# A change to a kernel

A Trainium2 kernel in raw Bass. Each change is traced through the code before it is run; then its result is given, and at the end why.

## The inputs

From the reference program:

~~~python
D_MODEL = 1024
BATCH = 1
SEQ = 256
DEPTH = 2
HEAD_DIM = 64
MLA_HEADS = 6
MLA_NOPE = 64
MLA_ROPE = 32
MLA_V = 64
MLA_QK = MLA_NOPE + MLA_ROPE
Q_LORA = 256
KV_LORA = 128
SWA_HEADS = 6
SWA_KV_HEADS = 2
SWA_GROUP = SWA_HEADS // SWA_KV_HEADS
WINDOW = 128
SB_HEADS = 4
BLOCK = 128
NUM_BUCKETS = 32
MAX_DISTANCE = 128
D_FF = 2816
ROPE_THETA = 10000.0
EPS = 1e-6
MLA_WIDTH = MLA_HEADS * MLA_V
SWA_WIDTH = SWA_HEADS * HEAD_DIM
SB_WIDTH = SB_HEADS * HEAD_DIM
D_MIX = MLA_WIDTH + SWA_WIDTH + SB_WIDTH
IN_SIZES = (Q_LORA, KV_LORA, MLA_ROPE,
            SWA_HEADS * HEAD_DIM, SWA_KV_HEADS * HEAD_DIM, SWA_KV_HEADS * HEAD_DIM,
            3 * SB_HEADS * HEAD_DIM)
D_IN = Q_LORA + KV_LORA + MLA_ROPE + (SWA_HEADS + 2 * SWA_KV_HEADS) * HEAD_DIM + 3 * SB_HEADS * HEAD_DIM
RET_HEADS = D_MODEL // 128
RET_QK_DIM = 64
RET_V_DIM = 128
RET_QK = RET_HEADS * RET_QK_DIM
RET_V = RET_HEADS * RET_V_DIM
CHUNK = 128
ROPE_BASE = 10000.0
POOL_WINDOWS = (2, 4, 8, 16)
def setup_inputs(seed=0):
    out = dict(first_inputs(seed))
    for name, value in second_inputs(seed + 1).items():
        if name != "x":
            out[name + "_2"] = value
    return out
def setup_inputs(seed=0):
    import zlib
    import numpy as np
    out = dict(_drawn_inputs(seed))
    spreads = {}
    factors = {'q_a_norm': 4.73,
     'mla_q_norm': 5.117,
     'mla_k_norm': 5.285,
     'swa_q_norm': 4.613,
     'swa_k_norm': 5.065,
     'sinks': 8.0,
     'b_ada_2': 4.198,
     'norm1_2': 8.0,
     'pool_scale_2': 3.045,
     'norm2_2': 7.736,
     'final_norm_2': 2.843}
    for name, (base, spread) in spreads.items():
        noise = np.random.default_rng([zlib.crc32(name.encode()), seed]).standard_normal(out[name].shape)
        drawn = base * np.exp(spread * noise) if base else spread * noise
        out[name] = __import__('jax').numpy.asarray(drawn.astype(out[name].dtype))
    for name, factor in factors.items():
        out[name] = (out[name] * factor).astype(out[name].dtype)
    return out
~~~

## The kernel

This version passes the check below. Parts that the changes do not touch are left out, as marked.

~~~python
from contextlib import ExitStack
import math
import numpy as np
import concourse.bass as bass
from concourse import mybir
F32 = mybir.dt.float32
F32R = mybir.dt.float32r
I32 = mybir.dt.int32
BF16 = mybir.dt.bfloat16
ALU = mybir.AluOpType
ACT = mybir.ActivationFunctionType
AX = mybir.AxisListType.X
# ... lines 13 to 20 left out
MH, MQK, MNOPE, MROPE, MV = 6, 96, 64, 32, 64
QL, KVL = 256, 128
WH, WKV, HD = 6, 2, 64
# ... lines 24 to 42 left out
PARTS = 7
# ... lines 44 to 51 left out
N_MOD = 30
# ... lines 53 to 101 left out
A_S = 3072
# ... lines 103 to 124 left out
def constants():
    c = np.zeros((P, C_END), np.float32)
    i = np.arange(P)
    row, col = i[:, None], i[None, :]
# ... lines 129 to 175 left out
X_BY_DVE = (0, 1, 5, 7)
X_AT = ((6, 0), (7, 0), (4, 0), (4, 256), (6, 0), (7, 0), (4, 0), (5, 0))
X_BY_ACT_FIRST = tuple(range(8))
X_BY_DVE_FIRST = tuple(range(8))
X_FIRST = (0, 4, 1, 5, 2, 6, 3, 7)
X_AT_FIRST = [((1, P * i), (0, P * i)) for i in range(4)]
X_TURNED = (1, 2, 4, 4, 5, 6, 7, 8)
# ... lines 183 to 191 left out
S_MIX, S_NSQ, S_GC = 60, 66, 82
# ... lines 193 to 197 left out
def need(eng, sem, value):
    if not isinstance(value, int) or value > 0:
        eng.wait_ge(sem, value)
def build(nc, A, out):
    with ExitStack() as ctx:
# ... lines 203 to 205 left out
        def S(name):
            if name not in sems:
                sems[name] = ctx.enter_context(nc.semaphore(name))
            return sems[name]
# ... lines 210 to 213 left out
        hhi, hlo = hx[:, 0], hx[:, 1]
# ... lines 215 to 218 left out
        bias = sb("window_bias", [P, WH, 384])
        modacc = sb("mod_acc", [P, 2, D])
        cond_row = modacc[:, 0, :]
        modc = sb("mod_cols", [P, 8 * N_MOD])
# ... lines 223 to 229 left out
        sclA = sb("scale_cols", [P, 8])
# ... lines 231 to 243 left out
        bank = [two_banks[i // 2][:, i % 2, :] for i in range(8)]
        GB = (4, 5)
        ATB, MB = 6, 7
# ... lines 247 to 312 left out
        for blk in range(2):
            for l in range(DEPTH):
                m0 = MOD_FIRST[2 * blk + l]
                if blk == 0:
                    phases.append(("ffn", n, dict(f=2 * l, gu=A["w_ffn1_gu"][l], down=A["w_ffn1_down"][l], g=V_NORMG + 24 * l, mod=m0, half=0.5)))
                    n += UNITS_FFN
                    phases.append(("mid1", n, dict(l=l, g=V_NORMG + 24 * l + 8, mod=m0 + 3)))
                    n += UNITS_MID1
                    phases.append(("ffn", n, dict(f=2 * l + 1, gu=A["w_ffn2_gu"][l], down=A["w_ffn2_down"][l], g=V_NORMG + 24 * l + 16, mod=m0 + 6, half=0.5)))
                    n += UNITS_FFN
                else:
                    phases.append(("mid2", n, dict(l=l, g=V_N1 + 8 * l, mod=m0, at=mid2_units(n, l))))
                    n += UNITS_MID2 + (8 if l == 1 else 0)
                    phases.append(("ffn", n, dict(f=4 + l, gu=A["w_ffn_in_2"][l], down=A["w_ffn_out_2"][l], g=V_N2 + 8 * l, mod=m0 + 3, half=1.0)))
# ... lines 327 to 351 left out
        def mod_rows(m):
            name, layer, col = mod_source(m // 8)
# ... lines 354 to 356 left out
            return A[name][layer][col + k * P:col + (k + 1) * P, :]
        def x_group(g, i):
            t, j = divmod(X_FIRST[g] if i == 0 else g, 4)
            return hf[:, (i + g) % 4, :].rearrange("p (k n) -> p k n", k=2), (slice(2 * j, 2 * j + 2), slice(P * t, P * (t + 1)))
        def x_block(pair, k, first):
            if first:
                return X_AT_FIRST[X_FIRST.index(pair) % 4][k]
            if pair == 0 and k == 1:
                return 5, 256
            b, c0 = X_AT[pair]
            return b, c0 + P * k
        def x_chunk(g, i, k, first):
            b, c0 = x_block(X_FIRST[g] if first else g, k, first)
            return hf[:, (i + g) % 4, P * k:P * (k + 1)], bank[b][:, c0:c0 + P]
        def x_turned(g):
            return 4 if g < 4 else 8
        def x_is_scaled(eng, k, g):
            if k == 1:
                if g in X_BY_ACT_FIRST:
                    eng.wait_ge(S("scaled_by_act"), X_BY_ACT_FIRST.index(g) + 1)
                if g in X_BY_DVE_FIRST:
                    eng.wait_ge(S("scaled_by_dve"), X_BY_DVE_FIRST.index(g) + 1)
                return
            if g in X_BY_ACT:
                eng.wait_ge(S("scaled_by_act"), 5 * (k - 1) + X_BY_ACT.index(g) + 4)
            if g in X_BY_DVE:
                eng.wait_ge(S("scaled_by_dve"), 4 * (k - 1) + X_BY_DVE.index(g) + 5)
# ... lines 384 to 396 left out
        def mod_load(eng, m):
# ... lines 398 to 400 left out
            else:
                need(eng, S("mod_used"), taken(was + 1))
# ... lines 403 to 544 left out
        def _(pool):
            def gate_bcast(k):
# ... lines 547 to 549 left out
                need(pool, S("x_done"), X_DONE * (k - 1))
# ... lines 551 to 594 left out
            for k, (kind, _, a) in enumerate(phases, 1):
                if kind == "ffn":
                    need(pool, S("x_done"), X_DONE * (k - 1))
# ... lines 598 to 646 left out
        def _(act):
# ... lines 648 to 652 left out
            def hi_static(n, width):
                slot = n % RING
                raw_wait(act, n)
                need(act, S("mm_done"), n - PARTS + 1)
                nc.scalar.activation(whi[:, n % PARTS, 0:width], raw[:, slot, 0:width], ACT.Copy).then_inc(S("hi_done"), credit(n))
# ... lines 658 to 663 left out
            nc.scalar.activation(table_col[:, :], stat[:, S_EPS:S_EPS + 1], ACT.Sqrt)
            tr, turned = [0], [0]
            def squares(k, t, h):
                if k == 1:
                    act.wait_ge(S("x_loaded"), 16)
                elif (t, h) == (1, 0):
                    act.wait_ge(S("x_late"), k - 1)
                else:
                    act.wait_ge(S("x_done"), X_DONE * (k - 2) + (1, 2, 0, 3)[2 * t + h])
                c = slice(512 * h, 512 * (h + 1))
                at = stat[:, 2 * t + h:2 * t + h + 1]
                then(nc.scalar.activation(xn[:, t, c], x[:, t, c], ACT.Square, scale=D ** -0.5, accum_out=at))
                if h == 0:
                    then(nc.scalar.activation(at, at, ACT.Identity, bias=stat[:, S_EPS:S_EPS + 1]))
            def root(k, t):
                nc.scalar.activation(stat[:, 4 + t:5 + t], stat[:, 2 * t + 1:2 * t + 2], ACT.Sqrt, bias=stat[:, 2 * t:2 * t + 1])\
                    .then_inc(S("rms_ready"), 1)
                act.wait_ge(S("rstd_ready"), 2 * (k - 1) + t + 1)
            def scale_x(t, c0, c1, sem):
                nc.scalar.activation(xn[:, t, c0:c1], x[:, t, c0:c1], ACT.Copy, scale=stat[:, 6 + t:7 + t]).then_inc(S(sem), 1)
            def x_scaled(a, g, first=False, parts=(0, 1)):
                act.wait_ge(S("tr_ready"), turned[0] + (x_turned(g) if first else X_TURNED[g]))
                need(act, S("hlo_done"), tr[0] + g - 3)
                for k in parts:
                    c = 2 * ((X_FIRST[g] if first else g) % 4) + k
                    to, src = x_chunk(g, tr[0], k, first)
                    ins = nc.scalar.activation(to, src, ACT.Identity, scale=sclA[:, c:c + 1], bias=modc[:, 8 * a["mod"] + c:8 * a["mod"] + c + 1])
                ins.then_inc(S("scaled_by_act"), 1)
            def x_hi(g):
# ... lines 693 to 703 stand in the diff
            def norm_stage(k, after):
                squares(k, 0, 0)
                squares(k, 0, 1)
                root(k, 0)
                for c0, c1 in ((0, 256), (512, 1024)):
                    scale_x(0, c0, c1, "xn0_ready")
                if after is not None:
                    split_block0(after)
                if k == 1:
                    squares(k, 1, 0)
                squares(k, 1, 1)
                if k > 1:
                    act.wait_ge(S("x_done"), X_DONE * (k - 2) + 4)
                root(k, 1)
                scale_x(1, 512, 1024, "xn1b_ready")
                if after is not None:
# ... lines 720 to 727 stand in the diff
                x_scaled(after[2], 3)
                x_hi(3)
            def split_block1(after):
                x_scaled(after[2], 4)
                x_hi(4)
                x_hi(5)
                x_scaled(after[2], 6)
                x_hi(6)
                x_hi(7)
                x_split_done()
            def split_groups(chunks, scale=None, products=None, banks=TRB, tiles=None):
                for c in range(0, chunks, 2):
                    if products is None:
                        turned[0] += 1
                        act.wait_ge(S("tr_ready"), turned[0])
                    else:
                        act.wait_ge(S("mm_done"), products + c // 2)
                    w = min(2, chunks - c)
                    to, src = parts_at(tiles or hT_tiles(hhi, 0), c, w), bank[banks[c // 2]][:, 0:SEQ * w]
                    if scale is None:
                        ins = nc.scalar.activation(to, src, ACT.Copy)
                    else:
                        for k in range(w):
                            part = slice(SEQ * k, SEQ * (k + 1))
                            ins = nc.scalar.activation(to[:, part], src[:, part], ACT.Copy, scale=scale[:, c + k:c + k + 1])
                    ins.then_inc(S("hhi_done"), 1)
                    tr[0] += 1
            ffn_n, x_n, o_n, mid1_n, mid2_n = [0], [0], [0], [0], [0]
            def gate_rows(half, b=MB):
                x_n[0] += 1
                act.wait_ge(S("gate_turned"), x_n[0])
                need(act, S("gate_written"), 16 * (x_n[0] - 1))
                nc.scalar.activation(gate_r[:, :], bank[b][0:8, 256:384], ACT.Copy, scale=half).then_inc(S("gate_copied"), 1)
# ... lines 761 to 769 left out
            def first_phase(a):
# ... lines 771 to 773 left out
                x_scaled(a, 0, True, (1,))
                x_scaled(a, 1, True, (1,))
                x_hi(0)
                x_hi(1)
                x_scaled(a, 2, True, (1,))
                x_hi(2)
                hi_static(RING + 1, SLOT)
                x_scaled(a, 3, True, (1,))
# ... lines 782 to 786 left out
                x_scaled(a, 4, True, (1,))
                x_hi(4)
                hi_static(RING + 4, SLOT)
                x_scaled(a, 5, True, (1,))
                x_hi(5)
                hi_static(RING + 5, SLOT)
                for g in (6, 7):
                    x_scaled(a, g, True, (1,))
# ... lines 795 to 797 left out
            for kind, n0, a in phases:
                o_n[0] += 1
                if o_n[0] > 1:
                    norm_stage(o_n[0], (kind, n0, a))
                else:
                    first_phase(a)
                if kind == "ffn":
# ... lines 805 to 807 left out
                    def silu(j, end):
                        act.wait_ge(S("mm_done"), end)
                        need(act, S("act_ready"), rows_made + j)
                        for t in range(NT):
                            nc.scalar.activation(sg_t[:, t, :], bank[gu_banks(j)[t]][:, 0:256], ACT.Silu).then_inc(S("silu_done"), 1)
                    def act_hi(j, used, b=ATB):
                        act.wait_ge(S("actT_ready"), rows_made + j + 1)
                        act.wait_ge(S("mm_done"), used)
                        nc.scalar.activation(ahi[:, j % 2].rearrange("p k n -> p (k n)"), bank[b][:, :], ACT.Copy)\
                            .then_inc(S("ahi_done"), 1)
                    def cross(b, j, end):
                        act.wait_ge(S("mm_done"), end)
                        need(act, S("half_by_dve"), made_half(f, b, j, "sum") - 4)
                        nc.scalar.activation(cross_t[:, j], half_banks(j)[:, :, 256:512], ACT.Copy).then_inc(S("half_by_act"), 1)
# ... lines 822 to 824 left out
                    def half_hi(b, j):
                        act.wait_ge(S("half_by_dve"), made_half(f, b, j, "made"))
                        nc.scalar.activation(ahi[:, b % 2, j, :], sum_t[:, j, 0], ACT.Copy).then_inc(S("ahi_done" if j else "half_by_act"), 1)
# ... lines 828 to 836 left out
                    if f in loads_cond:
                        act.wait_ge(S("cond_loaded"), 16 * (loads_cond.index(f) + 1))
# ... lines 839 to 883 left out
                elif kind == "mid1":
# ... lines 885 to 887 left out
                    def take(c0, c1, b, end):
                        act.wait_ge(S("mm_done"), end)
                        nc.scalar.activation(proj[:, 0, c0:c1], bank[b][:, 0:c1 - c0], ACT.Copy).then_inc(S("strip_copied0"), 1)
# ... lines 891 to 898 left out
                    for t in range(NT):
                        for c0, c1, st in ((0, QL, 8 + t), (QL, O_KPE, 10 + t), (O_KPE, O_WQ, 28 + t)):
                            ins = nc.scalar.activation(ar(at, c1 - c0), proj[:, t, c0:c1], ACT.Square, accum_out=stat[:, st:st + 1])
                            at += c1 - c0
# ... lines 903 to 905 left out
                    for c in range(3):
                        act.wait_ge(S("latT_ready"), 2 * m + 1 + c // 2)
                        src, to, _ = latent(c)
                        ins = nc.scalar.activation(to, src, ACT.Copy, scale=latg[:, c:c + 1])
# ... lines 910 to 917 left out
                    for u in range(2):
                        ins = nc.scalar.activation(qk1[:, 0, 3 * u:3 * u + 3, :].rearrange("p h n -> p (h n)"), bank[2 * u][:, 0:288], ACT.Copy)
# ... lines 920 to 926 left out
                    for u in range(2):
                        ins = nc.scalar.activation(kv[:, 0, 3 * u:3 * u + 3, :].rearrange("p h n -> p (h n)"), bank[4 + 2 * u][:, 0:384], ACT.Copy)
                    ins.then_inc(S("up_copied"), 1)
                    for j in range(2):
                        act.wait_ge(S("sbT_ready"), 2 * m + j + 1)
                        nc.scalar.activation(pairT[:, 5 + 2 * j:7 + 2 * j, :].rearrange("p h n -> p (h n)"), bank[j][:, :], ACT.Copy)\
# ... lines 933 to 943 left out
                    nc.scalar.activation(part_hi[:, 768:1024], con[:, C_TRI:C_TRI + 256], ACT.Copy)
# ... lines 945 to 950 left out
                    def stick_hi(h):
# ... lines 952 to 954 left out
                        nc.scalar.activation(stick_part(part_hi, h), sb_u(h), ACT.Copy).then_inc(S("soft_ready"), 1)
# ... lines 956 to 973 left out
                    def qk_copy(g):
                        act.wait_ge(S("qkT_ready"), 6 * m + g + 1)
                        to, src = qk_turned(g)
                        scale = stat[0:MQK, S_GC + l:S_GC + l + 1] if g < 3 else 1.0
                        nc.scalar.activation(to, src, ACT.Copy, scale=scale).then_inc(S("qkT_copied_act"), 1)
# ... lines 979 to 988 left out
                    def out_hi(g):
                        act.wait_ge(S("outT_ready"), 5 * m + g + 1)
                        for i in range(len(OUT_GROUPS[g][0])):
                            c, src = out_part(g, i)
                            ins = nc.scalar.activation(hhi[:, c, :], src, ACT.Copy, scale=vec[:, V_ON + 8 * l + c:V_ON + 8 * l + c + 1])
                        ins.then_inc(S("out_hi"), 1)
                    def copy_probs(h):
# ... lines 996 to 998 left out
                        nc.scalar.activation(pt_t[:, h % 2, :], bank[2 + h % 2][:, 0:384], ACT.Copy).then_inc(S("pt_copied"), 1)
                    for h in range(12):
# ... lines 1001 to 1003 left out
                        for b, (c0, c1) in enumerate(((0, P), (P, 3 * P))):
                            ins = nc.scalar.activation(sc_t[:, r, c0:c1], sc_t[:, r, c0:c1], ACT.Exp, scale=-1.0,
                                                       bias=nmax[:, 2 * h + b:2 * h + b + 1], accum_out=rsum[:, 2 * h + b:2 * h + b + 1])
# ... lines 1007 to 1009 left out
                        if h == 2:
                            act.wait_ge(S("sb_pv_done"), SH * (m + 1))
                            nc.scalar.activation(mix[:, 0, 768:1024], bank[6][:, 0:256], ACT.Copy).then_inc(S("sb_copied"), 1)
# ... lines 1013 to 1036 left out
                    nc.scalar.activation(mix[:, 0, 384:768], mix[:, 0, 384:768], ACT.Copy, scale=stat[:, S_MIX + 4:S_MIX + 5])\
# ... lines 1038 to 1045 left out
                else:
# ... lines 1047 to 1049 left out
                    def strip(s):
# ... lines 1051 to 1062 left out
                        else:
                            dst = {0: qk2[:, 0, 0:512], 1: qk2[:, 0, 512:1024], 2: v2[:, 0, 0:512], 3: v2[:, 0, 512:1024], 6: p2[:, 0, :]}[s]
                            nc.scalar.activation(dst, b[:, :], ACT.Copy).then_inc(S("strip2_copied0"), 1)
# ... lines 1066 to 1070 left out
                    for s in range(8):
# ... lines 1072 to 1076 left out
                        if s == 4:
                            for g in (1, 3):
                                act.wait_ge(S("qkT2_ready"), 4 * m + g + 1)
                                nc.scalar.activation(qkT2[:, 2 * g:2 * g + 2, :].rearrange("p h n -> p (h n)"), bank[6 + g % 2][:, :], ACT.Copy)\
# ... lines 1081 to 1098 left out
                    split_groups(4, banks=TRB[2:4], tiles=hT_tiles(hhi, 4))
                    for g in range(2):
                        act.wait_ge(S("pool_ready"), 2 * m + g + 1)
                        nc.scalar.activation(pool_parts(whi, at(48), g), bank[6 + g][:, :], ACT.Copy)\
# ... lines 1103 to 1113 left out
                    split_groups(4, banks=TRB_MERGED[2:4], tiles=hT_tiles(hhi, 4))
# ... lines 1115 to 1117 left out
            last = o_n[0] + 1
            def scale_first(h):
                c = slice(512 * h, 512 * (h + 1))
                act.wait_ge(S("out_ready"), h + 1)
                nc.scalar.activation(modw[0][:, c], modw[0][:, c], ACT.Copy, scale=stat[:, 6:7]).then_inc(S("xn0_ready"), 1)
            def last_squares(i, c0, c1, at):
                act.wait_ge(S("x_done"), X_DONE * (last - 2) + 3 + i)
                return nc.scalar.activation(xn[:, 1, c0:c1], x[:, 1, c0:c1], ACT.Square, scale=D ** -0.5, accum_out=stat[:, at:at + 1])
# ... lines 1126 to 1134 left out
            nc.scalar.activation(stat[:, 5:6], stat[:, 3:4], ACT.Sqrt, bias=stat[:, LAST_SUM + 1:LAST_SUM + 2]).then_inc(S("rms_ready"), 1)
            act.wait_ge(S("out_ready"), 3)
            act.wait_ge(S("rstd_ready"), 2 * (last - 1) + 3)
            then(nc.scalar.activation(last_x[:, 512:D], last_x[:, 512:D], ACT.Copy, scale=stat[:, 7:8]))
            act.dma_start(out[0, P:SEQ, 512:D], last_x[:, 512:D]).then_inc(S("out_stored"), 16)
        @block.vector
        def _(dve):
# ... lines 1142 to 1153 left out
            for q in (1, 2, 5):
                r0, r1 = BIAS_ROWS[q]
                c = P * (q // 2) + 64 * (q % 2)
                V.memset(bias[P - r1:P - r0, :, c:c + 64], 0.0)
# ... lines 1158 to 1183 left out
            def bias_reach(q):
# ... lines 1185 to 1188 left out
                q0, kb, c0 = (0, P, P)[q // 2], (0, 0, 1)[q // 2], 16 * (q % 2)
                r0, r1 = BIAS_ROWS[q]
                V.tensor_tensor(reached[REACHED_AT[q]][:, :, r0:r1], posf_q[:, q0 + r0:q0 + r1].unsqueeze(1).broadcast_to([P, 16, r1 - r0]),
                                posf_k[:, kb, c0:c0 + 16].unsqueeze(2).broadcast_to([P, 16, r1 - r0]), ALU.is_ge).then_inc(S("reached"), 1)
# ... lines 1193 to 1214 left out
            tr, turned = [0], [0]
            cnt = {}
            def rope(tiles, cos, sin, heads, half, sem):
# ... lines 1218 to 1230 left out
                ins.then_inc(S(sem), 1)
# ... lines 1232 to 1243 left out
            def x_scale1(k):
                dve.wait_ge(S("rstd_ready"), 2 * k)
                for c0 in (0, 256):
                    V.tensor_scalar(xn[:, 1, c0:c0 + 256], x[:, 1, c0:c0 + 256], stat[:, 7:8], None, ALU.mult).then_inc(S("xn1a_ready"), 1)
            def x_scaled(a, g, parts=(0, 1), first=False):
                dve.wait_ge(S("tr_ready"), turned[0] + (x_turned(g) if first else X_TURNED[g]))
                need(dve, S("hlo_done"), tr[0] + g - 3)
                for k in parts:
                    c = 2 * ((X_FIRST[g] if first else g) % 4) + k
                    to, src = x_chunk(g, tr[0], k, first)
                    ins = V.tensor_scalar(to, src, sclA[:, c:c + 1], modc[:, 8 * a["mod"] + c:8 * a["mod"] + c + 1], ALU.mult, ALU.add)
                    if k == parts[-1]:
                        ins.then_inc(S("scaled_by_dve"), 1)
            def x_low(g):
                src, at = x_group(g, tr[0])
                x_is_scaled(dve, scales[0], g)
                dve.wait_ge(S("hhi_done"), tr[0] + g + 1)
                V.tensor_tensor(hlo[:, at[0], at[1]], src, hhi[:, at[0], at[1]].bitcast(F32), ALU.subtract).then_inc(S("hlo_done"), 1)
# ... lines 1262 to 1264 left out
            def split_groups(chunks, scale=None, by_pe=True, banks=TRB, tiles=(None, None)):
                for c in range(0, chunks, 2):
# ... lines 1267 to 1269 left out
                    dve.wait_ge(S("hhi_done"), tr[0] + 1)
# ... lines 1271 to 1276 left out
                    ins.then_inc(S("hlo_done"), 1)
# ... lines 1278 to 1285 left out
                V.tensor_tensor(xn[:, t, c], bank[2 * t + h][:, :], gate_b[:, c], ALU.mult).then_inc(S("x_gated"), 1)
# ... lines 1287 to 1366 left out
            def scale_cols(a):
# ... lines 1368 to 1372 left out
                V.scalar_tensor_tensor(sclA[:, :], sc, 1.0, vec[:, a["g"]:a["g"] + 8], ALU.add, ALU.mult).then_inc(S("scale_ready"), 1)
# ... lines 1374 to 1404 left out
            for kind, n0, a in phases:
# ... lines 1406 to 1435 left out
                after = phases[phase[0]] if phase[0] < len(phases) else None
                if kind == "ffn":
# ... lines 1438 to 1471 left out
                    if f in loads_cond and f > 0:
                        dve.wait_ge(S("cond_row_ready"), loads_cond.index(f) + 1)
# ... lines 1474 to 1540 left out
                elif kind == "mid1":
# ... lines 1542 to 1544 left out
                    def take(c0, c1, b, end):
                        dve.wait_ge(S("mm_done"), end)
                        V.tensor_copy(proj[:, 1, c0:c1], bank[b][:, 0:c1 - c0]).then_inc(S("strip_copied1"), 1)
# ... lines 1548 to 1585 left out
                    turn = ar(A_S, 768).rearrange("p (b t h n) -> p b t h n", b=2, t=NT, h=MH)
# ... lines 1587 to 1591 left out
                    V.tensor_tensor(qr[:, :, :, 16:32], turn[:, 1, :, :, 0:16], turn[:, 1, :, :, 16:32], ALU.add).then_inc(S("heads_normed"), 1)
# ... lines 1593 to 1640 left out
                    def out_lo(g):
                        dve.wait_ge(S("out_hi"), 5 * m + g + 1)
                        for i in range(len(OUT_GROUPS[g][0])):
                            c, src = out_part(g, i)
                            ins = V.scalar_tensor_tensor(hlo[:, c, :], src, vec[:, V_ON + 8 * l + c:V_ON + 8 * l + c + 1],
                                                         hhi[:, c, :].bitcast(F32), ALU.mult, ALU.subtract)
# ... lines 1647 to 1669 left out
                    for h in range(12):
# ... lines 1671 to 1675 left out
                        mask = con[:, C_MASKC:C_MASKC + 384] if h < MH else bias[:, h - MH, :]
# ... lines 1677 to 1679 left out
                        for b, (c0, c1) in enumerate(((0, P), (P, 3 * P))):
                            scale = stat[:, S_NSQ + MH * b + h:S_NSQ + MH * b + h + 1] if h < MH else -(HD ** -0.5)
                            ins = V.tensor_tensor_reduce(sc_t[:, r, c0:c1], bank[r][:, c0:c1], mask[:, c0:c1], scale, least,
# ... lines 1683 to 1707 left out
                        if h in (3, 6, 7):
                            lo_static(n0 + 20 + (3, 6, 7).index(h), SLOT)
# ... lines 1710 to 1751 left out
                    boundary(phase[0], end, after, 2 if kind == "ffn" else 0)
                else:
# ... lines 1754 to 1823 left out
                    split_groups(4, banks=TRB[2:4], tiles=[hT_tiles(w, 4) for w in (hhi, hlo)])
# ... lines 1825 to 1848 left out
                    for h in range(2):
# ... lines 1850 to 1863 left out
                        split_groups(KD // 2, banks=TRB_MERGED[2 * h:2 * h + 2], tiles=[(a[:, 0], a[:, 1]) if h == 0 else hT_tiles(w, 4) for a, w in ((ahi, hhi), (alo, hlo))])
# ... lines 1865 to 1868 left out
                    boundary(phase[0], end, after, 2 if kind == "ffn" else 0)
        @block.tensor
        def _(pe):
            T = nc.tensor
            def products(o, c, t, wh, wl, start, stop, hi_=hhi, lo_=hlo):
                sh, sl = hi_[:, c, P * t:P * (t + 1)], lo_[:, c, P * t:P * (t + 1)]
                T.matmul(o, sh, wh, start=start, stop=False)
                T.matmul(o, sh, wl, start=False, stop=False)
                return T.matmul(o, sl, wh, start=False, stop=stop)
            def strip_unit(slot, ready, u, last, banks, width, hi_=hhi, lo_=hlo, done=1):
                pe.wait_ge(S("hi_done"), ready)
                for i, src in enumerate((hi_, lo_)):
# ... lines 1881 to 1893 left out
            def rows_unit(slot, ready, c, first, last, hi_, lo_, first_bank=0, act=None):
                pe.wait_ge(S("hi_done"), ready)
                for i, src in enumerate((hi_, lo_)):
# ... lines 1897 to 1908 left out
            def last_three(n, rows, ready=None):
                def part(u, t, h, stop=False):
                    c, hi_, lo_ = rows[u]
                    wh = whi[:, (n + u) % PARTS, 512 * h:512 * (h + 1)]
                    wl = wlo[:, (n + u) % PARTS, 512 * h:512 * (h + 1)]
                    return products(bank[2 * t + h][:, :], c, t, wh, wl, False, stop, hi_, lo_)
# ... lines 1915 to 1936 left out
                o, tok = bank[3][:, :], slice(P, 2 * P)
                wh, wl = (w[:, (n + 2) % PARTS, 512:1024] for w in (whi, wlo))
                T.matmul(o, hi_[:, c, tok], wh, start=False, stop=False)
                if ph[0] < len(phases):
                    x_turn(0, (0,), ph[0] + 1)
                T.matmul(o, hi_[:, c, tok], wl, start=False, stop=False)
                if ph[0] < len(phases):
                    x_turn(0, (1,), ph[0] + 1)
                T.matmul(o, lo_[:, c, tok], wh, start=False, stop=True).then_inc(S("mm_done"), 3)
            def mod_unit(m):
                chunk, k = m // 8, m % 8
                mod_wait(pe, m)
                parts = mod_tile(m).rearrange("p (k r j) -> p r k j", r=4, j=32)
                for r in range(4):
                    ins = T.matmul(bank[sum_bank(chunk)][32 * r:32 * (r + 1), 0:256], silc[:, k:k + 1].broadcast_to([P, 32]), parts[:, r],
# ... lines 1952 to 1959 left out
            def bias_pass(q):
                pe.wait_ge(S("reached"), q + 1)
                need(pe, S("bias_taken"), q)
# ... lines 1963 to 1971 left out
            tr = [0]
            def transposes(src, chunks, banks=TRB, halves=None, first=0):
                for c in range(first, chunks, 2):
# ... lines 1975 to 1980 left out
                    ins.then_inc(S("tr_ready"), 1)
                    tr[0] += 1
            def hT_ready(c):
                pe.wait_ge(S("hlo_done"), tr[0] - KD // 2 + c // 2 + 1)
            def gate_turn(chunk, b=MB):
                chunk_is_ready(pe, chunk)
                T.transpose(bank[b][0:8, 256:384], modc[:, 8 * chunk:8 * chunk + 8], ident).then_inc(S("gate_turned"), 1)
            ph, ffn_n, mid1_n, mid2_n = [0], [0], [0], [0]
            pe.wait_ge(S("constants_set"), 2)
            def x_turn(t, pairs, k):
                for j in pairs:
# ... lines 1992 to 1999 left out
                    for i in range(2):
                        c = 2 * j + i
                        b, c0 = x_block(4 * t + j, i, k == 1)
                        ins = T.transpose(bank[b][:, c0:c0 + P], xn[:, t, P * c:P * (c + 1)], ident)
                    ins.then_inc(S("tr_ready"), 1)
            def opening_unit(n, banks, u):
                slot = n % PARTS
                pe.wait_ge(S("hi_done"), n + 1)
                for src, sem in ((hhi, "hhi_done"), (hlo, "hlo_done")):
                    for t in range(NT):
                        pe.wait_ge(S(sem), tr[0] + 2 * u + t + 1)
                        for c in range(2):
                            T.matmul(bank[banks[t]][:, :], src[:, 2 * u + c, P * t:P * (t + 1)], whi[:, slot, 512 * c:512 * (c + 1)],
                                     start=sem == "hhi_done" and u == 0 and c == 0, stop=False)
                pe.wait_ge(S("lo_done"), n + 1)
                for t in range(NT):
                    for c in range(2):
                        ins = T.matmul(bank[banks[t]][:, :], hhi[:, 2 * u + c, P * t:P * (t + 1)], wlo[:, slot, 512 * c:512 * (c + 1)],
                                       start=False, stop=u == 3 and c == 1)
                ins.then_inc(S("mm_done"), 1)
            def opening(n):
# ... lines 2021 to 2027 left out
                pe.wait_ge(S("const_loaded"), 16)
                x_turn(0, (0, 1), 1)
                mod_unit(5)
                mod_unit(6)
                mod_unit(7)
                x_turn(1, (0, 1), 1)
                bias_pass(2)
                keep_warm(WARM[0], 2)
                for u in range(4):
                    b, k = FIRST_UNITS[u]
                    if u == 2:
                        pe.wait_ge(S("bias_taken"), BIAS_WHOLE)
                        for m in range(8, 12):
                            mod_unit(m)
                        pe.wait_ge(S("scaled_by_dve"), 4)
                        pe.wait_ge(S("scaled_by_act"), 4)
                        x_turn(0, (2, 3), 1)
                        x_turn(1, (2, 3), 1)
                    if u == 3:
                        for m in range(12, 16):
                            mod_unit(m)
                    opening_unit(n + u, strips[b], k)
            def first_strip(n, banks, k):
                for g in range(X_GROUPS):
                    t, u = divmod(X_FIRST[g] if k == 1 else g, 4)
                    if t == 0:
                        pe.wait_ge(S("lo_done"), n + u + 1)
                    o, tok = bank[banks[t]][:, :], slice(P * t, P * (t + 1))
                    wh = [whi[:, (n + u) % PARTS, 512 * c:512 * (c + 1)] for c in range(2)]
# ... lines 2057 to 2069 stand in the diff
                        T.matmul(o, hhi[:, 2 * u + c, tok], wl[c], start=False, stop=False)
                    if turns:
                        x_turn(1, (1,), k)
                    pe.wait_ge(S("hlo_done"), tr[0] + g + 1)
                    for c in range(2):
                        ins = T.matmul(o, hlo[:, 2 * u + c, tok], wh[c], start=False, stop=u == 3 and c == 1)
                    if t == 1:
                        ins.then_inc(S("mm_done"), 1)
                    if k > 1 and t == 0 and u == 3:
                        x_turn(1, (2, 3), k)
                tr[0] += X_GROUPS
            for kind, n0, a in phases:
                ph[0] += 1
                strip_banks = gu_banks(0) if kind == "ffn" else (0, 1)
                if ph[0] == 1:
                    pe.wait_ge(S("cond_ready"), 1)
                    opening(n0)
                else:
                    x_turn(0, (2, 3), ph[0])
                    first_strip(n0, strip_banks, ph[0])
                if kind == "ffn":
                    f = ffn_n[0]
                    ffn_n[0] += 1
                    def gate_up(c, u0, u1):
                        for u in range(u0, u1):
                            strip_unit((c + u) % PARTS, c + u + 1, u, u == 3, GB, 512)
                    rows_made = made_by_rows(f)
                    def turned_unit(n, j, q):
                        pe.wait_ge(S("hi_done"), n + 1)
# ... lines 2099 to 2103 left out
                        for kind in (1, 0):
                            for k in range(4):
                                ins = T.matmul(half_banks(j)[:, kind, 256:512], wlo[:, n % PARTS, 256 * k + P * kind:256 * k + P * (kind + 1)], hhi[:, 4 * q + k, :],
# ... lines 2107 to 2113 left out
                    def turn(j, b=ATB):
# ... lines 2115 to 2119 left out
                    for b in range(1, FIRST_TURNED[f]):
                        c = n0 + 4 + 6 * (b - 1)
                        if b == GATE_TURN:
                            gate_turn(a["mod"] + 2)
                        if b == 1:
                            for u in range(4, 8):
                                s, k = FIRST_UNITS[u]
                                opening_unit(n0 + u, gu_banks(s), k)
                                if u == 6:
                                    turn(0)
                                if u > 4:
                                    bias_part(u - 5)
                            tr[0] += X_GROUPS
# ... lines 2133 to 2141 left out
                        turn(b - 1)
# ... lines 2143 to 2149 left out
                    for b in range(FIRST_TURNED[f], STRIPS):
                        c = n0 + 4 + 6 * (b - 1)
                        for j in range(2):
# ... lines 2153 to 2161 left out
                            if b == GATE_TURN and j == 0:
                                pe.wait_ge(S("half_by_dve"), made_half(f, b - 1, 1, "sum"))
                                gate_turn(a["mod"] + 2)
                            if b == FIRST_TURNED[f] > 1 and j == 0:
                                turn(b - 1, 6)
                            turned_unit(c + 2 * j + 1, j, 1)
                            if b == 1 and j == 0:
                                turn(0, 0)
# ... lines 2170 to 2173 left out
                elif kind == "mid1":
# ... lines 2175 to 2190 left out
                    gate_turn(a["mod"] + 2, 5)
# ... lines 2192 to 2267 left out
                    def pv(h, probs, sem):
# ... lines 2269 to 2273 left out
                        T.matmul(bank[b + 1][:, c], probs[:, 2 * P:3 * P], v[1], start=False, stop=True).then_inc(S(sem), 1)
# ... lines 2275 to 2277 left out
                    def win_turn(j, b):
                        sources = [[proj[:, t, O_WQ + P * q:O_WQ + P * (q + 1)] for t in range(NT)] for q in range(3)]
                        sources += [[kdup[:, t, q].rearrange("p r n -> p (r n)") for t in range(NT)] for q in range(WKV)]
                        for i, src in enumerate(sources[2 * j:2 * j + 2]):
# ... lines 2282 to 2290 left out
                    def out_quarter(t, h):
                        for u in range(2):
                            n = n0 + 20 + u
                            pe.wait_ge(S("lo_done"), n + 1)
                            wh = whi[:, n % PARTS, 512 * h:512 * (h + 1)]
                            wl = wlo[:, n % PARTS, 512 * h:512 * (h + 1)]
                            ins = products(bank[2 * t + h][:, :], OUT_ROWS[u], t, wh, wl, u == 0, False)
# ... lines 2298 to 2361 left out
                    rows_unit(n % PARTS, n + 1, OUT_ROWS[2], False, False, hhi, hlo)
# ... lines 2363 to 2365 left out
                    for u in range(3, 5):
                        n = n0 + 20 + u
                        pe.wait_ge(S("out_lo"), 5 * m + (2, 3)[u - 3])
                        rows_unit(n % PARTS, n + 1, OUT_ROWS[u], False, False, hhi, hlo)
                    pe.wait_ge(S("out_lo"), 5 * m + 4)
                    last_three(n0 + 25, [(c, hhi, hlo) for c in OUT_ROWS[5:8]], ("out_lo", "out_lo", 5 * (m + 1)))
                else:
# ... lines 2373 to 2375 left out
                    def copied(s):
                        pe.wait_ge(S("strip2_copied0"), 11 * m + s + 1)
                        if s in by_dve:
                            pe.wait_ge(S("strip2_copied1"), 5 * m + by_dve.index(s) + 1)
# ... lines 2380 to 2387 left out
                    gate_turn(a["mod"] + 2)
# ... lines 2389 to 2451 left out
                    ret_groups = tr[0]
                    pe.wait_ge(S("hlo_done"), ret_groups - 2)
                    for g in range(4):
                        b, c0 = bank[6 + g // 2], 256 * (g % 2)
                        w = con2[:, C2_POOL + 384 * g:C2_POOL + 384 * (g + 1)]
                        s0, s1 = (p2[:, t, P * g:P * (g + 1)] for t in range(NT))
                        T.matmul(b[:, c0:c0 + P], s0, w[:, 0:P], start=True, stop=True)
                        T.matmul(b[:, c0 + P:c0 + 2 * P], s0, w[:, P:2 * P], start=True, stop=False)
                        ins = T.matmul(b[:, c0 + P:c0 + 2 * P], s1, w[:, 2 * P:3 * P], start=False, stop=True)
# ... lines 2461 to 2463 left out
                    def ret_units(k0, k1, n):
                        for k in range(k0, k1):
                            pe.wait_ge(S("hlo_done"), ret_groups - KD // 2 + k // 2 + 1)
                            rows_unit((n + k) % PARTS, n + k + 1, k, k == 0, k == 7, *(aT if k < 4 else (hhi, hlo)))
                    ret_units(0, 4, at(44))
                    pe.wait_ge(S("plo_done"), 2 * (m + 1))
                    for u in range(2):
                        n = at(48 + u)
                        pe.wait_ge(S("lo_done"), n + 1)
                        for k in range(2):
                            o = bank[TRB[u]][:, 256 * k:256 * (k + 1)]
                            wh, wl = (w[:, n % PARTS, P * k:P * (k + 1)] for w in (whi, wlo))
                            p_hi, p_lo = (pool_parts(w, at(48), u)[:, 256 * k:256 * (k + 1)] for w in (whi, wlo))
                            T.matmul(o, wh, p_hi, start=True, stop=False)
                            T.matmul(o, wh, p_lo, start=False, stop=False)
                            ins = T.matmul(o, wl, p_hi, start=False, stop=True)
                        ins.then_inc(S("mm_done"), 1)
                        tr[0] += 1
                    ret_units(4, 8, at(46))
                    pe.wait_ge(S("hlo_done"), tr[0])
                    def pool_rows(u, h):
# ... lines 2485 to 2487 left out
                        wh = whi[:, n % PARTS, 512 * h:512 * (h + 1)]
                        wl = wlo[:, n % PARTS, 512 * h:512 * (h + 1)]
                        for t in range(NT):
                            ins = products(bank[4 + 2 * t + h][:, :], u, t, wh, wl, u == 0, u == 3)
# ... lines 2492 to 2495 left out
                    def merged(half):
                        pe.wait_ge(S("merged_ready"), 2 * m + half + 1)
                        for g in (2 * half, 2 * half + 1):
# ... lines 2499 to 2501 left out
                            ins.then_inc(S("tr_ready"), 1)
                            tr[0] += 1
# ... lines 2504 to 2510 left out
                    for u in range(5):
# ... lines 2512 to 2514 left out
                        pe.wait_ge(S("hlo_done"), split + u // 2)
                        rows_unit(n % PARTS, n + 1, u, u == 0, False, *(aT if u < 4 else (hhi, hlo)))
                    pe.wait_ge(S("hlo_done"), split + 2)
# ... lines 2518 to 2526 left out
    for at, name in VECTORS:
        v = np.asarray(inputs[name]).reshape(-1, P)
        rows[at:at + len(v)] = v
    for at, name in ((V_GQ, "mla_q_norm"), (V_GK, "mla_k_norm")):
# ... lines 2531 to 2584 left out
~~~

## The check

Each version is built for the chip and then run in the instruction-level simulator with its race detector on. The run must end, and the outputs must be finite and agree with the reference within bounds. A version can fail by a data race, a semaphore race, a deadlock, NaN or inf, wrong values, a read of memory that it has not written, or a refusal by the build. The simulator fills memory that was never written with NaN and refuses most reads of bytes that still belong to an earlier tile. The race detector takes semaphore waits and drains, with what follows from them, as order. Queue order serves between TensorE's matmuls and transposes, except in the row-tile case below; on another engine it does not order a compute instruction's write after an earlier compute instruction's read, whatever the distance. It also counts as data races, when nothing orders them, two engines on one PSUM bank and 32-partition quadrant, reads included; two matmuls from different row tiles of one tiling mode into one bank and quadrant; and two Pool instructions in which different Q7 cores both read or both write the same 16 partitions, the cores being counted from each operand's start partition. A wait on an engine's compute instruction covers its earlier compute instructions. Most reads of SBUF or PSUM bytes last written under another tensor's name are refused, padding included.

## Change 1, to the kernel above

~~~diff
--- before.py
+++ after.py
@@ -693,11 +693,16 @@
                 src, at = x_group(g, tr[0])
                 x_is_scaled(act, o_n[0], g)
                 nc.scalar.activation(hhi[:, at[0], at[1]], src, ACT.Copy).then_inc(S("hhi_done"), 1)
-            def x_hi_first():
-                src, at = x_group(0, tr[0])
-                x_is_scaled(act, o_n[0], 0)
-                for k, sem in enumerate(("first_hi_done", "hhi_done")):
-                    nc.scalar.activation(hhi[:, at[0].start + k, at[1]], src[:, k, :], ACT.Copy).then_inc(S(sem), 1)
+            def x_first(a):
+                act.wait_ge(S("tr_ready"), turned[0] + X_TURNED[0])
+                need(act, S("hlo_done"), tr[0] - 3)
+                value, turn = x_chunk(0, tr[0], 1, False)
+                src, (c0, tok) = x_group(0, tr[0])
+                col, bias = sclA[:, 1:2], modc[:, 8 * a["mod"] + 1:8 * a["mod"] + 2]
+                nc.scalar.activation(hhi[:, c0.start + 1, tok], turn, ACT.Identity, scale=col, bias=bias).then_inc(S("first_hi_done"), 1)
+                act.wait_ge(S("scaled_by_dve"), 4 * (o_n[0] - 1) + X_BY_DVE.index(0) + 5)
+                nc.scalar.activation(hhi[:, c0.start, tok], src[:, 0, :], ACT.Copy).then_inc(S("hhi_done"), 1)
+                nc.scalar.activation(value, turn, ACT.Identity, scale=col, bias=bias).then_inc(S("scaled_by_act"), 1)
             def x_split_done():
                 tr[0] += X_GROUPS
                 turned[0] += 8
@@ -720,8 +725,7 @@
                     split_block1(after)
             def split_block0(after):
                 act.wait_ge(S("scale_ready"), o_n[0] - 1)
-                x_scaled(after[2], 0, parts=(1,))
-                x_hi_first()
+                x_first(after[2])
                 x_scaled(after[2], 2)
                 x_hi(1)
                 x_hi(2)
@@ -2057,13 +2061,15 @@
                     wl = [wlo[:, (n + u) % PARTS, 512 * c:512 * (c + 1)] for c in range(2)]
                     turns = k > 1 and t == 0 and u == 3
                     if g == 0:
+                        pe.wait_ge(S("scaled_by_dve"), 4 * (k - 1) + X_BY_DVE.index(0) + 5)
                         pe.wait_ge(S("first_hi_done"), k - 1)
+                        T.matmul(o, hhi[:, 1, tok], wh[1], start=True, stop=False)
+                        pe.wait_ge(S("hhi_done"), tr[0] + 1)
+                        T.matmul(o, hhi[:, 0, tok], wh[0], start=False, stop=False)
                     else:
                         pe.wait_ge(S("hhi_done"), tr[0] + g + 1)
-                    for c in range(2):
-                        if g == 0 and c == 1:
-                            pe.wait_ge(S("hhi_done"), tr[0] + 1)
-                        T.matmul(o, hhi[:, 2 * u + c, tok], wh[c], start=u == 0 and c == 0, stop=False)
+                        for c in range(2):
+                            T.matmul(o, hhi[:, 2 * u + c, tok], wh[c], start=u == 0 and c == 0, stop=False)
                     if turns:
                         x_turn(1, (0,), k)
                     for c in range(2):
~~~

### Trace

1. Hunks in order.
 - ACT `x_hi_first` becomes `x_first(a)`. It touches PSUM bank 5, `hhi` chunks 0 and 1, one `hf` slot, and the semaphores `tr_ready`, `hlo_done`, `first_hi_done`, `scaled_by_dve`, `hhi_done`, `scaled_by_act`.
 - `split_block0` calls `x_first(after[2])` in place of `x_scaled(..., 0, parts=(1,))` plus `x_hi_first()`.
 - PE `first_strip` at g == 0 adds a wait on `scaled_by_dve`, multiplies chunk 1 first with `start=True`, then waits `hhi_done` and multiplies chunk 0 with `start=False`. For other g the loop is unchanged.

2. Addresses. `x_chunk(0, tr[0], 1, False)` calls `x_block(0, 1, False)`, which returns `5, 256`. So `turn` is `bank[5][:, 256:384]` and `value` is `hf[:, tr[0] % 4, 128:256]`. `x_group(0, tr[0])` with `tr[0]` nonzero gives t, j = 0, 0, hence `c0 = slice(0, 2)` and `tok = slice(0, 128)`. The targets are `hhi[:, 1, 0:128]` and `hhi[:, 0, 0:128]`, the same bytes as before. All shapes are [128, 128].

3. Columns. The old loop used `c = 2 * (0 % 4) + 1 = 1`: `sclA[:, 1:2]` and `modc[:, 8*mod+1 : 8*mod+2]`. The new lines use exactly these. `scale_ready` is still waited on beforehand in `split_block0`.

4. Values. Is hi still the rounding of the stored value? Both ACT instructions compute Identity(scale*in+bias) of the same PSUM bytes, one into `hhi`, one into fp32 `hf`. The old path rounded the stored fp32 value by Copy. DVE's `x_low` subtracts `hhi` from `src`, so hi + lo still restores the value. ScalarE may read PSUM, and Identity with column scale and bias was already used on this source. The `hhi` tensor keeps its dtype, so the matmul operand is legal as before.

5. Semaphore counts. `X_BY_DVE` has four members. Phase 1 gives 8 DVE increments, each later phase 4, so before phase k the count is 8 + 4(k-2) = 4k. The wait 4(k-1)+0+5 = 4k+1 is group 0's own increment: 9 at k = 2, 13 at k = 3. ACT increments `scaled_by_act` once for group 0, as the old `x_scaled` did. `first_hi_done` rises once per `norm_stage` from k = 2 on, so `k - 1` is 1 at k = 2. `hhi_done` gets one increment for group 0. All totals are unchanged.

6. The `hhi_done` increment now precedes `scaled_by_act`. Can DVE read the `hf` chunk before `value` is written? `x_low(0)` calls `x_is_scaled(dve, scales[0], g)`, which by the constants 5*(k-1)+index+4 waits on the ACT increment attached to the value write, provided 0 is in `X_BY_ACT`. That tuple's line is left out. Its formula gives 5 entries per phase against 8 in phase 1 (k = 2: 9 for index 0), and the ACT calls are 0, 2, 3, 4, 6, which makes five. The same read in the old version also needed it. DVE waits for both increments, so order between the two semaphores does not matter.

7. Does ACT's second instruction read DVE's chunk 0 early? It reads `src[:, 0, :]` after `act.wait_ge(S("scaled_by_dve"), 4k+1)`, which DVE raises on the final part of group 0. It is closed by that wait.

8. The first `hhi` write now comes before that DVE wait. Which older readers of `hhi[:, 1, 0:128]` lose their order? PE readers: in `last_three` only `tok = slice(P, 2 * P)` reads stand after `x_turn(0, (0,), ...)`, and the `tr_ready` wait on that turn covers all earlier PE instructions. Those remaining reads touch other tokens. DVE readers (`x_low`, `out_lo`, split groups) had been awaited by PE through `hlo_done` or `out_lo` before its matmuls, so they follow transitively. Moreover `root(k, 0)` waits `rstd_ready` at 2(k-1)+1, covering DVE work up to the boundary. No reader printed falls in the gap.

9. The value write to the `hf` slot: the last `x_low` that read slot `tr % 4` is of group tr-4 or an earlier one, whose increment is number tr-3 or lower. `need(act, S("hlo_done"), tr[0] - 3)` covers it.

10. Bank 5 is now read a second time, after PE may have been released. Could PE write bank 5 then? `X_AT` sends pair 1 to bank 7, pairs 2 and 3 to bank 4, pair 4 to 6, pair 5 to 7, pair 6 to 4, and only pair 7 to bank 5. `x_turn(1, (2, 3), k)` is issued after t == 0, u == 3, where PE has passed `hhi_done >= tr+4`. ACT raises that in `x_hi(3)`, later than the value write, and a wait on it covers earlier ACT compute instructions. The strip's own bank for t = 0: `gu_banks` is left out; for the mids it is bank 0. For the ffn it cannot hold 5 through groups 4 to 7 sensibly, since pair 7's transpose would overwrite a strip sum there. The matmul of group 0 therefore does not reach bank 5.

11. DVE on bank 5 meanwhile: group 0's DVE part reads `X_AT[0]` = bank 6, group 1 reads bank 7, and `x_low(0)` reads SBUF and waits for the value write. Pair 7 comes after its own turn, whose transposes follow ACT's reads by step 10. The exact DVE sequence between groups is left out.

12. PE's bank reuse. The old `first_hi_done` implied DVE's group 0 scaling, hence DVE's earlier reads of the strip bank. ACT's new increment no longer implies it, but `pe.wait_ge(S("scaled_by_dve"), ...)` stands before the first matmul and restores it. Bank 6, rewritten by `x_turn(1, (0,), k)`, is covered by the same wait.

13. Accumulation. The first matmul uses `wh[1]` with `hhi[:, 1, tok]` and `start=True`, clearing the bits of the bank; then `wh[0]` with `hhi[:, 0, tok]` and `start=False` adds. Both span 512 columns and 128 partitions. The later products use `start=False`, and the closing stop is unchanged. For g = 4 (t = 1, u = 0, c = 0) `start` is still True. Only the sum order changes.

14. Deadlock? DVE group 0 waits on `tr_ready` and old `hlo_done` only. PE raised the first turn in `last_three` and issues `x_turn(0, (2, 3))` before the new wait. ACT waits on DVE, DVE's low waits on ACT, PE waits on both; no edge returns. `first_strip` is never called with k = 1, and `x_first` is not used by `first_phase`.

15. Weighing: no fault was found. The riskiest new access is the second ACT read of bank 5 while PE runs; it is closed by PE's `hhi_done` wait at `tr[0] + g + 1` before pair 7 is turned. The early strip start is closed by the added `scaled_by_dve` wait. The remaining doubt lies in omitted lines. A pass is expected.

Verdict before the run: it passes the check (chance of passing: 90 in 100).

### Result

The version passed the check. It also gave the right result on a Trainium2 chip.

## Why change 1 passed

A near version failed with a data race:

~~~text
PsumBankConflict: PSUM bank conflict (core 0): PE WRITE(banks2) and the earlier DVE READ(banks2) both use PSUM bank 2, partitions 0-31, and nothing orders them: the earlier instruction is DVE instruction #509 and engine PE is only synchronized with DVE instructions through #508.
Prior Instruction I-6371 : DVE TensorTensor wait:S[acc_done]>=6 out=[dt.float32@arena_set+5632:[[15360, 128], [1, 512]]] in=[dt.float32@banks2_set:[[1024, 128], [1, 512]], dt.float32@gate_bcast_set:[[1024, 128], [1, 512]]] op=AluOpType.mult  update:S[x_gated]++1
[cut]
~~~

From that version to this one:

~~~diff
--- before.py
+++ after.py
@@ -2062,4 +2062,5 @@
                     turns = k > 1 and t == 0 and u == 3
                     if g == 0:
+                        pe.wait_ge(S("scaled_by_dve"), 4 * (k - 1) + X_BY_DVE.index(0) + 5)
                         pe.wait_ge(S("first_hi_done"), k - 1)
                         T.matmul(o, hhi[:, 1, tok], wh[1], start=True, stop=False)
~~~

The easiest place to break was the strip's first matmul, `T.matmul(o, hhi[:, 1, tok], wh[1], start=True, stop=False)`. The removed `x_hi_first` raised `first_hi_done` only after `x_is_scaled(act, o_n[0], 0)`, which also waited for DVE's part of group 0. That carried DVE's earlier PSUM reads to PE. `x_first` raises it before its `scaled_by_dve` wait, so it no longer does.

The version holds because `pe.wait_ge(S("scaled_by_dve"), 4 * (k - 1) + X_BY_DVE.index(0) + 5)` precedes that matmul. It asks for 4k+1, group 0's own increment, and by the checker's rule a wait on a compute instruction covers that engine's earlier compute instructions.

The near version lacks only this line. Its message names DVE's `x_gated` multiply, instruction #509, reading bank 2, with PE synchronized only through #508. The source is `V.tensor_tensor(xn[:, t, c], bank[2 * t + h][:, :], gate_b[:, c], ALU.mult)`, with t = 1, h = 0. The PE write is likely the strip's opening matmul; the message does not identify it, and `gu_banks` is left out.

The Trainium skill's PSUM page makes two engines in one bank and quadrant at the same time a real collision on the chip, reads included. The near version on a chip: not run.

The trace in hindsight. The forecast was right. Step 12 decided it: the old `first_hi_done` carried DVE's reads of the strip bank, and the added wait restores that order. Step 5's target recounts correctly: 8 + 4(k-2) = 4k before phase k, so the wait is 4k+1, 9 at k = 2 and 13 at k = 3. Step 6 rested on the unprinted `X_BY_ACT`, step 8 partly on an unprinted boundary, step 10 on the unprinted `gu_banks` with "cannot hold 5" as an inference, and step 11 on the omitted DVE order. The pass settles these doubts for the checker; the chip run shows only a right result there.

To carry over. When a semaphore increment is moved ahead of a wait inside its producer, list what that wait carried on to the consumer, including another engine's earlier PSUM reads, and check that the consumer waits for it, directly or transitively, before its first write to that bank.
